# Router logits accumulated in two column groups of the PE array and merged during the turn to token rows

A Trainium2 kernel in Tile, reviewed for correctness before it was run.

## The reference

~~~python
import math
import jax, jax.numpy as jnp
from jax import lax
import numpy as np
D_MODEL = 2048
BATCH = 1
SEQ = 256
DEPTH = 1
MIX_WIDTH = D_MODEL
ATTN_WIDTH = MIX_WIDTH // 2
POOL_WIDTH = MIX_WIDTH - ATTN_WIDTH
N_DIFF_HEADS = 8
DIFF_HEAD_DIM = ATTN_WIDTH // N_DIFF_HEADS // 2
DIFF_V_DIM = 2 * DIFF_HEAD_DIM
POOL_WINDOWS = (2, 4, 8, 16)
N_POOL_GROUPS = len(POOL_WINDOWS)
POOL_GROUP_DIM = POOL_WIDTH // N_POOL_GROUPS
IN_WIDTH = 3 * ATTN_WIDTH + POOL_WIDTH
N_EXPERT_GROUPS = 4
EXPERTS_PER_GROUP = 8
N_EXPERTS = N_EXPERT_GROUPS * EXPERTS_PER_GROUP
TOP_K_FINE = 2
D_FF_EXPERT = D_MODEL // 4
Q_BLOCK = 128
RMS_EPS = 1e-6
NEG_INF = -1e30
kernel_name = "hymba_diffattn_pool_hmoe_block"
def rmsnorm(x, g):
    xf = x.astype(jnp.float32)
    y = xf * lax.rsqrt(jnp.mean(xf * xf, axis=-1, keepdims=True) + RMS_EPS)
    return (y * g.astype(jnp.float32)).astype(x.dtype)
def alibi_slopes(n_heads):
    return jnp.exp2(-8.0 * jnp.arange(1, n_heads + 1, dtype=jnp.float32) / n_heads)
def diff_attention(q, k, v, lam, subln_g, lam_init):
    B, S = q.shape[0], q.shape[1]
    nb = S // Q_BLOCK
    q1 = q[:, :, :, 0].transpose(0, 2, 1, 3)
    q2 = q[:, :, :, 1].transpose(0, 2, 1, 3)
    k1 = k[:, :, :, 0].transpose(0, 2, 1, 3)
    k2 = k[:, :, :, 1].transpose(0, 2, 1, 3)
    vh = v.transpose(0, 2, 1, 3)
    scale = DIFF_HEAD_DIM ** -0.5
    slopes = alibi_slopes(N_DIFF_HEADS)
    key_pos = jnp.arange(S, dtype=jnp.int32)
    def to_blocks(t):
        return t.reshape(B, N_DIFF_HEADS, nb, Q_BLOCK, -1).transpose(2, 0, 1, 3, 4)
    def block(args):
        q1i, q2i, bi = args
        qpos = bi * Q_BLOCK + jnp.arange(Q_BLOCK, dtype=jnp.int32)
        dist = qpos[:, None] - key_pos[None, :]
        bias = jnp.where(dist[None] >= 0,
                         -slopes[:, None, None] * dist[None].astype(jnp.float32),
                         NEG_INF)
        s1 = jnp.einsum('bhqd,bhkd->bhqk', q1i, k1).astype(jnp.float32) * scale + bias
        s2 = jnp.einsum('bhqd,bhkd->bhqk', q2i, k2).astype(jnp.float32) * scale + bias
        a = jax.nn.softmax(s1, axis=-1) - lam * jax.nn.softmax(s2, axis=-1)
        return jnp.einsum('bhqk,bhkv->bhqv', a.astype(vh.dtype), vh)
    out = lax.map(block, (to_blocks(q1), to_blocks(q2), jnp.arange(nb, dtype=jnp.int32)))
    out = out.transpose(1, 2, 0, 3, 4).reshape(B, N_DIFF_HEADS, S, DIFF_V_DIM)
    out = rmsnorm(out, subln_g) * (1.0 - lam_init)
    return out.transpose(0, 2, 1, 3).reshape(B, S, ATTN_WIDTH)
def pool_mixer(u, pool_w, pool_scale):
    B, S = u.shape[0], u.shape[1]
    ug = u.reshape(B, S, N_POOL_GROUPS, POOL_GROUP_DIM)
    pos = jnp.arange(S, dtype=jnp.int32)
    outs = []
    for gi, w in enumerate(POOL_WINDOWS):
        ch = ug[:, :, gi, :].astype(jnp.float32)
        csum = jnp.pad(jnp.cumsum(ch, axis=1), ((0, 0), (1, 0), (0, 0)))
        lag = jnp.pad(csum, ((0, 0), (w - 1, 0), (0, 0)))[:, :S]
        count = jnp.minimum(pos + 1, w).astype(jnp.float32)
        mean = (csum[:, 1:] - lag) / count[None, :, None]
        outs.append(mean - ch)
    pooled = jnp.stack(outs, axis=2).astype(u.dtype)
    mixed = jnp.einsum('bsgc,gce->bsge', pooled, pool_w)
    return mixed.reshape(B, S, POOL_WIDTH) * pool_scale
def hierarchical_moe(xn, w_coarse, b_coarse, w_fine, b_fine, w_gate, w_up, w_down):
    B, S, D = xn.shape
    T = B * S
    xt = xn.reshape(T, D)
    tok = jnp.arange(T, dtype=jnp.int32)
    coarse = jnp.einsum('td,dg->tg', xt, w_coarse).astype(jnp.float32) + b_coarse.astype(jnp.float32)
    gsel = jnp.argmax(coarse, axis=-1)
    p_group = jax.nn.softmax(coarse, axis=-1)[tok, gsel]
    fine = jnp.einsum('td,gde->tge', xt, w_fine).astype(jnp.float32) + b_fine.astype(jnp.float32)[None]
    fine_sel = fine[tok, gsel]
    top_v, top_i = lax.top_k(fine_sel, TOP_K_FINE)
    wts = jax.nn.softmax(top_v, axis=-1) * p_group[:, None]
    eidx = gsel[:, None] * EXPERTS_PER_GROUP + top_i
    combine = jnp.sum(jax.nn.one_hot(eidx, N_EXPERTS, dtype=jnp.float32) * wts[..., None], axis=1)
    combine = combine.astype(xn.dtype)
    y = jnp.zeros((T, D), dtype=xn.dtype)
    for g in range(N_EXPERT_GROUPS):
        sl = slice(g * EXPERTS_PER_GROUP, (g + 1) * EXPERTS_PER_GROUP)
        hg = jnp.einsum('td,edf->tef', xt, w_gate[sl])
        hu = jnp.einsum('td,edf->tef', xt, w_up[sl])
        h = jax.nn.silu(hg) * hu * combine[:, sl, None]
        y = y + jnp.einsum('tef,efd->td', h, w_down[sl])
    return y.reshape(B, S, D)
def setup_inputs(seed: int = 0) -> dict:
    key = jax.random.key(seed)
    ks = jax.random.split(key, 20)
    f32 = jnp.float32
    L, D = DEPTH, D_MODEL
    def nrm(k, shape, scale):
        return jax.random.normal(k, shape, f32) * scale
    return {
        "x": jax.random.normal(ks[0], (BATCH, SEQ, D), f32),
        "norm1_g": 1.0 + nrm(ks[1], (L, D), 0.02),
        "w_in": nrm(ks[2], (L, D, IN_WIDTH), D ** -0.5),
        "lambda_q1": nrm(ks[3], (L, DIFF_HEAD_DIM), 0.1),
        "lambda_k1": nrm(ks[4], (L, DIFF_HEAD_DIM), 0.1),
        "lambda_q2": nrm(ks[5], (L, DIFF_HEAD_DIM), 0.1),
        "lambda_k2": nrm(ks[6], (L, DIFF_HEAD_DIM), 0.1),
        "subln_g": 1.0 + nrm(ks[7], (L, DIFF_V_DIM), 0.02),
        "pool_w": nrm(ks[8], (L, N_POOL_GROUPS, POOL_GROUP_DIM, POOL_GROUP_DIM), POOL_GROUP_DIM ** -0.5),
        "pool_scale": 1.0 + nrm(ks[9], (L, POOL_WIDTH), 0.1),
        "w_out": nrm(ks[10], (L, MIX_WIDTH, D), MIX_WIDTH ** -0.5),
        "norm2_g": 1.0 + nrm(ks[11], (L, D), 0.02),
        "w_coarse": nrm(ks[12], (L, D, N_EXPERT_GROUPS), D ** -0.5),
        "b_coarse": nrm(ks[13], (L, N_EXPERT_GROUPS), 0.01),
        "w_fine": nrm(ks[14], (L, N_EXPERT_GROUPS, D, EXPERTS_PER_GROUP), D ** -0.5),
        "b_fine": nrm(ks[15], (L, N_EXPERT_GROUPS, EXPERTS_PER_GROUP), 0.01),
        "w_gate": nrm(ks[16], (L, N_EXPERTS, D, D_FF_EXPERT), D ** -0.5),
        "w_up": nrm(ks[17], (L, N_EXPERTS, D, D_FF_EXPERT), D ** -0.5),
        "w_down": nrm(ks[18], (L, N_EXPERTS, D_FF_EXPERT, D), D_FF_EXPERT ** -0.5),
        "final_norm_g": 1.0 + nrm(ks[19], (D,), 0.02),
    }
def reference(x, norm1_g, w_in, lambda_q1, lambda_k1, lambda_q2, lambda_k2, subln_g,
              pool_w, pool_scale, w_out, norm2_g, w_coarse, b_coarse, w_fine, b_fine,
              w_gate, w_up, w_down, final_norm_g):
    B, S, D = x.shape
    h = x
    for l in range(DEPTH):
        lam_init = 0.8 - 0.6 * math.exp(-0.3 * l)
        xn = rmsnorm(h, norm1_g[l])
        proj = jnp.einsum('bsd,de->bse', xn, w_in[l])
        q = proj[..., :ATTN_WIDTH].reshape(B, S, N_DIFF_HEADS, 2, DIFF_HEAD_DIM)
        k = proj[..., ATTN_WIDTH:2 * ATTN_WIDTH].reshape(B, S, N_DIFF_HEADS, 2, DIFF_HEAD_DIM)
        v = proj[..., 2 * ATTN_WIDTH:3 * ATTN_WIDTH].reshape(B, S, N_DIFF_HEADS, DIFF_V_DIM)
        u = proj[..., 3 * ATTN_WIDTH:]
        lam = (jnp.exp(jnp.sum(lambda_q1[l].astype(jnp.float32) * lambda_k1[l].astype(jnp.float32)))
               - jnp.exp(jnp.sum(lambda_q2[l].astype(jnp.float32) * lambda_k2[l].astype(jnp.float32)))
               + lam_init)
        attn_out = diff_attention(q, k, v, lam, subln_g[l], lam_init)
        pool_out = pool_mixer(u, pool_w[l], pool_scale[l])
        mixed = jnp.concatenate([attn_out, pool_out], axis=-1)
        h = h + jnp.einsum('bsm,md->bsd', mixed, w_out[l])
        hn = rmsnorm(h, norm2_g[l])
        h = h + hierarchical_moe(hn, w_coarse[l], b_coarse[l], w_fine[l], b_fine[l],
                                 w_gate[l], w_up[l], w_down[l])
    return rmsnorm(h, final_norm_g)
_drawn_inputs = setup_inputs
def setup_inputs(seed=0):
    import zlib
    import numpy as np
    out = dict(_drawn_inputs(seed))
    spreads = {}
    factors = {'lambda_q2': 54.732,
     'subln_g': 3.14,
     'b_coarse': 30.129,
     'b_fine': 13.991,
     'final_norm_g': 8.466,
     'norm2_g': 3.24}
    for name, (base, spread) in spreads.items():
        noise = np.random.default_rng([zlib.crc32(name.encode()), seed]).standard_normal(out[name].shape)
        drawn = base * np.exp(spread * noise) if base else spread * noise
        out[name] = __import__('jax').numpy.asarray(drawn.astype(out[name].dtype))
    for name, factor in factors.items():
        out[name] = (out[name] * factor).astype(out[name].dtype)
    return out
~~~

## The kernel before

This version passed the check below.

Parts that the change does not touch are left out, as marked.

~~~python
import math
from contextlib import ExitStack
import concourse.bass as bass
import concourse.tile as tile
from concourse import mybir
from concourse.masks import make_identity
from concourse._compat import with_exitstack
F32 = mybir.dt.float32
F32R = mybir.dt.float32r
BF16 = mybir.dt.bfloat16
I32 = mybir.dt.int32
AF = mybir.ActivationFunctionType
OP = mybir.AluOpType
AX = mybir.AxisListType
P = 128
T = 2
S = 256
D = 2048
KT = D // P
NCK = 512
NH = 8
HD = 64
VD = 128
NG = 4
EG = 8
NE = NG * EG
FF = 512
NR = NG + NE
C = 32
EB = P // C
EPS = 1e-6
GU_ORDER = ([(h, m) for h in range(2) for m in range(2)], [(h, m) for m in range(2) for h in range(2)])
WINDOWS = (2, 4, 8, 16)
LAM_INIT = 0.8 - 0.6 * math.exp(-0.3 * 0)
N1, N2, N3 = 4, 3, 1
UN = 4096
AHEAD = 3
@with_exitstack
def hybrid_block(ctx: ExitStack, tc: tile.TileContext, x, xT, par, lam4d, rbias, w_in, pool_w, w_out, w_out_b,
                 w_gate, w_up, w_down, out):
    nc = tc.nc
    SB = lambda name, side, bufs=1: tc.tile_pool(name=name, bufs=bufs, side=side, reuse_waits="tile")
# ... lines 43 to 48 left out
    def PS(name):
        return psum.enter_context(tc.tile_pool(name=name, bufs=4, space=bass.MemoryType.PSUM, reuse_waits="tile"))
# ... lines 51 to 53 left out
    def bank(name):
        return psB.tile([P, 512], F32, tag="b", name=name)
    def wunit(name):
        return wpool.tile([P, UN], F32, tag="w", name=name, bufs=N1)
    pv = const.tile([P, 4 * KT + KT * NR + 9], F32, name="par")
# ... lines 59 to 81 left out
    for j in range(4):
        xr = front.tile([P, 4, S], F32, tag="t4", name=f"xraw{j}", bufs=4)
# ... lines 84 to 96 left out
    for t in range(T):
        nc.sync.dma_start(xt[t], xv[t])
    nc.sync.dma_start(pv[:, KT:], par[:, KT:])
    lam4 = front.tile([P, 4, HD], F32, name="lam4")
    nc.sync.dma_start(lam4, lam4d[None].to_broadcast([P, 4, HD]))
    rb = const.tile([P, NR], F32, name="rb")
    nc.sync.dma_start(rb, rbias.to_broadcast([P, NR]))
    ones_b = const.tile([P, P], BF16, name="ones_b")
    nc.vector.memset(ones_b, 1.0)
    zero_b = front.tile([P, NCK], BF16, tag="k1", name="zero_b")
    nc.vector.memset(zero_b, 0.0)
    def keep_warm(rhs, n, name, stands=None):
        pw_ = bank(name)
        for _ in range(n):
            nc.tensor.matmul(pw_[:, 0:rhs.shape[-1]], ones_b if stands is None else stands, rhs, start=True, stop=True)
    keep_warm(zero_b, 10, "warm0")
    nc.scalar.activation(const.tile([P, 1], F32, tag="root", name="exp0", bufs=2), ones_b[:, 0:1], AF.Exp)
    ident = const.tile([P, P], F32, name="ident")
    make_identity(nc, ident)
    ip = front.tile([P, 3 * P], I32, name="ip")
    negd = front.tile([P, 3 * P], F32, name="negd")
    nc.gpsimd.iota(ip[:, 0:P], pattern=[[1, P]], base=0, channel_multiplier=-1)
    nc.gpsimd.iota(ip[:, P:3 * P], pattern=[[1, 2 * P]], base=-P, channel_multiplier=-1)
    nc.vector.tensor_copy(negd, ip)
    for s in (slice(0, P), slice(2 * P, 3 * P)):
        nc.gpsimd.affine_select(out=negd[:, s], in_=negd[:, s], compare_op=OP.is_ge, fill=-1e33,
                                base=0, pattern=[[-1, P]], channel_multiplier=1)
    ones = const.tile([P, P], F32, name="ones")
    nc.vector.memset(ones, 1.0)
    tri_b = const.tile([P, P], BF16, name="tri_b")
    nc.vector.tensor_scalar(tri_b, ip[:, 0:P], 0.0, None, op0=OP.is_ge)
    iota_s = const.tile([P, EB, C], F32, name="iota_s")
    nc.gpsimd.iota(iota_s, pattern=[[0, EB], [1, C]], base=1, channel_multiplier=0,
                   allow_small_or_imprecise_dtypes=True)
    low = const.tile([P, EG, EG], F32, name="low")
    nc.vector.memset(low, 0.0)
    for i in range(1, EG):
        nc.vector.memset(low[:, i, 0:i], 1.0)
    iota_m = const.tile([P, NG], F32, name="iota_m")
    nc.gpsimd.iota(iota_m, pattern=[[1, NG]], base=-NG, channel_multiplier=0,
                   allow_small_or_imprecise_dtypes=True)
    sel = const.tile([P, C], F32, name="sel")
    nc.vector.tensor_add(sel, ident[:, 0:C], ident[:, C:2 * C])
    nc.vector.tensor_add(sel, sel, ident[:, 2 * C:3 * C])
    nc.vector.tensor_add(sel, sel, ident[:, 3 * C:4 * C])
    def rsqrt(pool, dst, ssq, n, tag):
        shp = list(ssq.shape)
        a = pool.tile(shp, F32, tag=tag + "a", name=tag + "a")
        nc.vector.tensor_scalar(a, ssq, 1.0 / n, EPS, op0=OP.mult, op1=OP.add)
        h = pool.tile(shp, I32, tag=tag + "h", name=tag + "h")
        nc.vector.tensor_scalar(h, a.bitcast(I32), 1, None, op0=OP.logical_shift_right)
        nc.vector.tensor_scalar(dst.bitcast(I32), h, -1.0, float(0x5F3759DF), op0=OP.mult, op1=OP.add)
        q = pool.tile(shp, F32, tag=tag + "q", name=tag + "q")
# ... lines 150 to 153 left out
    def rsqrt_of(dst, a, tag):
        q = const.tile(list(a.shape), F32, tag=tag + "q", name=tag + "q", bufs=2)
# ... lines 156 to 161 left out
    def load_root(after):
        nc.scalar.activation(const.tile([P, 1], F32, tag="root", name="root", bufs=2), after, AF.Sqrt, scale=0.0)
    xhi = [front.tile([P, 8, S], F32R, name=f"xhi{i}") for i in range(2)]
    xlo = [front.tile([P, 8, S], F32R, name=f"xlo{i}") for i in range(2)]
# ... lines 166 to 170 left out
    mhi = [mpool.tile([P, 8, S], F32R, tag="m", name=f"mhi{i}", bufs=4) for i in range(2)]
    mlo = [mpool.tile([P, 8, S], F32R, tag="m", name=f"mlo{i}", bufs=4) for i in range(2)]
# ... lines 173 to 176 left out
    def split(s_):
# ... lines 178 to 182 left out
        hi, lo = (stage.tile([P, NCK], F32R, tag=n, name=f"{n}{s_}", bufs=AHEAD + 1)
                  .rearrange("p (k n) -> p k n", k=k) for n in ("whi", "wlo"))
        w = u[:, i * k:i * k + k, :]
        nc.scalar.copy(hi, w)
        nc.vector.tensor_sub(lo, w, hi.bitcast(F32))
        parts[s_] = hi, lo
    def multiply(s_):
        c, jj, i = steps[s_]
        whi, wlo = parts.pop(s_)
        ks, n = whi.shape[1:]
        first, last = s_ == start[c], s_ == start[c + 1] - 1
        if first:
            accs[c] = [psA.tile([P, NCK], F32, tag="acc", name=f"acc{c}_{t}")[:, 0:n] for t in range(2)]
        for kk in range(ks):
            k = (4 * orders[c][jj] + i) * ks + kk
            st, sp = first and kk == 0, last and kk == ks - 1
            ahi, alo = ((v[k // 8][:, k % 8, :] for v in (xhi, xlo)) if c < 8 else
                        (v[k // 8][:, k % 8, :] for v in (mhi, mlo)))
            if c < 2 or c >= 8:
                for t in range(T):
                    tp = slice(t * P, (t + 1) * P)
                    nc.tensor.matmul(accs[c][t], ahi[:, tp], whi[:, kk, :], start=st, stop=False)
                    nc.tensor.matmul(accs[c][t], ahi[:, tp], wlo[:, kk, :], start=False, stop=False)
                    nc.tensor.matmul(accs[c][t], alo[:, tp], whi[:, kk, :], start=False, stop=sp)
            else:
                for ct in range(4):
                    o = accs[c][ct // 2][:, ct % 2 * S:ct % 2 * S + S]
                    wh, wl = whi[:, kk, ct * P:(ct + 1) * P], wlo[:, kk, ct * P:(ct + 1) * P]
                    for l, r, b, e in ((wh, ahi, st and ct % 2 == 0, False), (wh, alo, False, False),
                                       (wl, ahi, False, sp)):
                        nc.tensor.matmul(o, l, r, start=b, stop=e, skip_group_check=True)
    along = [[] for _ in range(len(steps) + 1)]
    def at(step):
# ... lines 216 to 219 left out
    ssq1 = const.tile([P, T], F32, tag="ss", name="ssq1")
    ssq1p = const.tile([P, T, 4], F32, tag="ssq", name="ssq1p")
    rstd1 = const.tile([P, T], F32, tag="rstd", name="rstd1")
    rrow = front.tile([P, S], F32, name="rrow")
    rrow2 = rrow[:, None, :].to_broadcast([P, 2, S])
    nlam = const.tile([P, 1], F32, name="nlam")
    inv = front.tile([P, 16], F32, name="inv")
    def x_squares(t):
        for n in range(4):
            cs = slice(n * NCK, (n + 1) * NCK)
            nc.scalar.activation(xt[t][:, cs], xt[t][:, cs], AF.Square, accum_out=ssq1p[:, t, n:n + 1])
    at(24)(lambda: x_squares(0))
    at(26)(lambda: x_squares(1))
    @at(28)
    def _():
        nc.vector.tensor_reduce(ssq1, ssq1p, axis=AX.X, op=OP.add)
        rsqrt(const, rstd1, ssq1, D, "n")
        dg = front.tile([P, T, P], F32, tag="k1", name="dg")
        for t in range(T):
            nc.vector.tensor_scalar(dg[:, t, :], ident, rstd1[:, t:t + 1], None, op0=OP.mult)
        evac_v(0)
        @at(32)
        def _():
            prr = bank("prr")
            nc.tensor.matmul(prr[:, 0:S], ones, dg.rearrange("p t s -> p (t s)"), start=True, stop=True)
            nc.vector.tensor_copy(rrow, prr[:, 0:S])
    vt = front.tile([P, T, 8 * VD], F32, name="vt")
# ... lines 247 to 252 left out
    def _():
        lj, ls = lam4[:, 0::2, :], const.tile([P, 2], F32, name="ls")
# ... lines 255 to 259 left out
        nc.vector.tensor_scalar(sg, sg, 1.0 - LAM_INIT, None, op0=OP.mult)
        nc.vector.tensor_tensor(wr, wr, g2c[:, :, None].to_broadcast([P, KT, NR]), op=OP.mult)
        nc.gpsimd.iota(inv, pattern=[[1, 16]], base=1, channel_multiplier=0, allow_small_or_imprecise_dtypes=True)
        nc.vector.reciprocal(inv, inv)
    rng = (slice(0, P), slice(P, 3 * P))
    qk, heads, sums = {}, {}, {}
    def evac_qk(c, i):
        d = qk[c, i] = front.tile([P, 4, S], F32, tag="t4", name=f"{'qk'[i]}{c}", bufs=4)
# ... lines 268 to 274 left out
    def scores(h):
        c = h // 4
        if h % 4 == 0:
            heads[c] = front.tile([P, 4, T, VD], F32, tag="t4", name=f"o{c}", bufs=4)
            sums[c] = front.tile([P, 4, T], F32, tag="ss", name=f"ss{c}", bufs=2)
        q, k = (qk[c, i][:, h % 4, :] for i in range(2))
        s = front.tile([P, 2, 3 * P], F32, tag="s", name=f"s{h}", bufs=2)
        sc = [bank(f"sc{h}_{c}") for c in range(2)]
        for ts, ss, ks in ((slice(0, P), slice(0, P), slice(0, P)), (slice(P, 3 * P), slice(P, S), slice(0, S))):
            for c in range(2):
                r = slice(c * HD, (c + 1) * HD)
                nc.tensor.matmul(sc[c][:, ts], q[r, ss], k[r, ks], start=True, stop=True)
        for c in range(2):
            nc.vector.scalar_tensor_tensor(s[:, c, :], negd, 2.0 ** (-8.0 * (h + 1) / NH),
                                           sc[c][:, 0:3 * P], op0=OP.mult, op1=OP.add)
        nm = front.tile([P, 2, 2], F32, tag="nm", name=f"nm{h}", bufs=2)
        sm = front.tile([P, 2, 2], F32, tag="sm", name=f"sm{h}", bufs=2)
        for t in range(T):
            nc.vector.tensor_reduce(nm[:, t, :], s[:, :, rng[t]], axis=AX.X, op=OP.max, negate=True)
        for t in range(T):
            for c in range(2):
# ... lines 296 to 304 left out
    def turn(h):
        s = qk.pop(("s", h))
        pa = bank(f"pa{h}")
        for i in range(3):
            nc.tensor.transpose(pa[:, i * P:(i + 1) * P], s[:, 0, i * P:(i + 1) * P], ident)
        aT = qk["a", h] = front.tile([P, 3 * P], F32, tag="aT", name=f"aT{h}", bufs=2)
        nc.scalar.copy(aT, pa[:, 0:3 * P])
    def values(h):
        aT, o, ss = qk.pop(("a", h)), heads[h // 4][:, h % 4], sums[h // 4][:, h % 4, :]
        po = bank(f"po{h}").rearrange("p (t n) -> p t n", t=4)
        hc = slice(h * VD, (h + 1) * VD)
        nc.tensor.matmul(po[:, 0, :], aT[:, 0:P], vt[:, 0, hc], start=True, stop=True)
        nc.tensor.matmul(po[:, 1, :], aT[:, P:2 * P], vt[:, 0, hc], start=True, stop=False)
        nc.tensor.matmul(po[:, 1, :], aT[:, 2 * P:3 * P], vt[:, 1, hc], start=False, stop=True)
        nc.vector.tensor_copy(o, po[:, 0:T, :])
        sq = front.tile([P, VD], F32, tag="sq", name=f"sq{h}", bufs=2)
# ... lines 321 to 327 left out
    def sub_norm(c):
        rs = front.tile([P, 4, T], F32, tag="rs", name=f"rs{c}", bufs=2)
        rsqrt(front, rs, sums[c], VD, "sub")
        nc.vector.tensor_tensor(heads[c], heads[c], rs[:, :, :, None].to_broadcast([P, 4, T, VD]), op=OP.mult)
    def heads_out(c):
        for i in range(4):
            pm = bank(f"pm{c}{i}")
            for t in range(T):
                nc.tensor.transpose(pm[:, t * P:(t + 1) * P], heads[c][:, i, t, :], ident)
            put_mixed(4 * c + i, pm[:, 0:S], sg)
    for c in range(2):
# ... lines 339 to 349 left out
    def windows(gi):
        w, acc = WINDOWS[gi], accs[6 + gi // 2][gi % 2]
        ug = front.tile([P, 2, 16 + S], F32, tag="ug", name=f"ug{gi}", bufs=2)
# ... lines 353 to 355 left out
        while n < w:
            lo = 16 - (w - 2 * n)
            nxt = front.tile([P, 2, 16 + S], F32, tag="win", name=f"win{gi}_{n}", bufs=2)
            nc.vector.tensor_add(nxt[:, :, lo:], cur[:, :, lo:], cur[:, :, lo - n:16 + S - n])
            cur, n = nxt, 2 * n
        pd = pools[gi] = front.tile([P, 2, S], F32, tag="pd", name=f"pd{gi}", bufs=2)
# ... lines 362 to 365 left out
    def pool_out(gi):
        pd = pools.pop(gi)
        pp = bank(f"pp{gi}").rearrange("p (e s) -> p e s", e=2)
        for et in range(2):
# ... lines 370 to 380 left out
    for gi in range(4):
        at(start[7 + gi // 2] + 2 * (gi % 2))(lambda gi=gi: windows(gi))
        at(start[7 + gi // 2] + 6 + 2 * (gi % 2))(lambda gi=gi: pool_out(gi))
    ht, lgp, xb = [], [], {}
    back = None
    cols = [(n * NCK, NCK) for n in range(3)] + [(3 * NCK + n * NCK // 2, NCK // 2) for n in range(2)]
    ssq2 = const.tile([P, T, 5], F32, name="ssq2")
    def load_x(n):
        c0, cn = cols[n]
        for t in range(T):
            xb[n, t] = back.tile([P, NCK], F32, tag="eo" + "hl"[t], name=f"xb{n}{t}", bufs=1)[:, 0:cn]
            nc.gpsimd.dma_start(xb[n, t], xv[t][:, c0:c0 + cn])
    def by_rows(t, n):
        c0, cn = cols[n]
        return ht[t].rearrange("s k p -> s p k")[:, c0 // KT:(c0 + cn) // KT, :]
    def keep_h(n):
        for t in range(T):
            nc.scalar.copy(by_rows(t, n), xb[n, t].rearrange("s (p k) -> s p k", k=KT))
    def residual(n):
        if n == 0:
            lgp.append(bank("lgp"))
        for t in range(T):
            h, acc = xb[n, t], accs[8 + n][t]
            nc.vector.tensor_add(h, h, acc)
            if t and n == 4:
                nc.vector.scalar_tensor_tensor(acc, h, 1.0, h, op0=OP.mult, op1=OP.mult,
                                               accum_out=ssq2[:, t, n:n + 1])
            else:
                nc.scalar.activation(acc, h, AF.Square, accum_out=ssq2[:, t, n:n + 1])
    ss2 = const.tile([P, T], F32, name="ss2")
    @at(start[12] + 4)
    def _():
        nc.vector.tensor_reduce(ss2, ssq2[:, :, 0:4], axis=AX.X, op=OP.add)
        nc.vector.tensor_scalar(ss2, ss2, 1.0 / D, EPS, op0=OP.mult, op1=OP.add)
        load_root(ss2[:, 0:1])
    hTs = {}
    def turn_h(n):
        half = cols[n][1] // P // 2
        for i in range(2):
            pt = bank(f"hTp{n}{i}").rearrange("p (k t s) -> p k t s", k=2, t=T)[:, 0:half]
            for t in range(T):
                for kk in range(half):
                    c0 = (half * i + kk) * P
                    nc.tensor.transpose(pt[:, kk, t, :], xb[n, t][:, c0:c0 + P], ident)
            hT = hTs[n, i] = back.tile([P, 2, T, P], F32, tag=f"part{i}", name=f"hT{n}{i}", bufs=1)[:, 0:half]
            (nc.scalar.copy if i else nc.vector.tensor_copy)(hT, pt)
    def logits(n):
        c0, cn = cols[n]
        half = cn // P // 2
        for i in range(2):
            hT = hTs.pop((n, i))
            for kk in range(half):
                k = c0 // P + half * i + kk
                nc.tensor.matmul(lgp[0][0:NR, 0:S], wr[:, k, :], hT[:, kk].rearrange("p t s -> p (t s)"),
                                 start=(k == 0), stop=(k == KT - 1))
    for n in range(4):
        at(start[9 + n])(lambda n=n: residual(n))
        at(start[9 + n] + 2)(lambda n=n: turn_h(n))
        at(start[9 + n] + 3)(lambda n=n: keep_h(n))
        at(start[9 + n] + 4)(lambda n=n: (logits(n), load_x(n + 1)))
    for s_ in range(AHEAD):
        split_x(s_)
        split(s_)
    for s_ in range(len(steps)):
        if s_ + AHEAD < KT:
            split_x(s_ + AHEAD)
        if s_ + AHEAD < len(steps):
            split(s_ + AHEAD)
        if s_ == start[8] + 12:
            right.close()
            back = right.enter_context(SB("back", "right"))
            for t in range(T):
                ht.append(back.tile([P, KT, P], F32, name=f"h{t}"))
            load_x(0)
        for f in along[s_]:
            f()
        multiply(s_)
    residual(4)
    turn_h(4)
    logits(4)
    nc.vector.scalar_tensor_tensor(ss2, ssq2[:, :, 4], 1.0 / D, ss2, op0=OP.mult, op1=OP.add)
    rstd2 = const.tile([P, T], F32, name="rstd2")
    root2 = rsqrt_of(rstd2, ss2, "n2")
    hot = back.tile([P, NCK // 2], BF16, tag="hot", name="hot", bufs=1)
    nc.scalar.copy(hot, xb[4, 0])
    keep_warm(hot, 8, "warm1")
    lgT = back.tile([P, T, P], F32, tag="bk", name="lgT", bufs=2)[0:NR]
    pl = bank("pl").rearrange("p (t c) -> p t c", t=T)
    turned = nc.scalar.copy(lgT.rearrange("p t s -> p (t s)"), lgp[0][0:NR, 0:S])
    for t in range(T):
        plt = nc.tensor.transpose(pl[:, t, 0:NR], lgT[:, t, :], ident[0:NR, 0:NR])
    with tc.issue_after(plt.ins):
        keep_warm(hot, 34, "warm11")
    lg = const.tile([P, T, NR], F32, name="lg")
    for t in range(T):
        nc.vector.scalar_tensor_tensor(lg[:, t, :], pl[:, t, 0:NR], rstd2[:, t:t + 1], rb,
                                       op0=OP.mult, op1=OP.add)
    with tc.issue_after(turned.ins):
        keep_h(4)
    left.close()
    psum.close()
    stage2 = left.enter_context(SB("stage2", "left"))
    psA, psB = PS("psA2"), PS("psB2")
    def small(name, *shape):
        return const.tile([P, *shape], F32, name=name)
    coarse = lg[:, :, 0:NG]
    fine = lg[:, :, NG:].rearrange("p t (g e) -> p t g e", g=NG)
    ohg, cm, cat = small("ohg", T, NG), small("cm", T), small("cat", T)
    nc.vector.tensor_reduce(cm, coarse, axis=AX.X, op=OP.max)
    for t in range(T):
        nc.vector.scalar_tensor_tensor(ohg[:, t, :], coarse[:, t, :], cm[:, t:t + 1], iota_m,
                                       op0=OP.is_equal, op1=OP.mult)
    nc.vector.tensor_reduce(cat, ohg, axis=AX.X, op=OP.min)
    nc.vector.tensor_tensor(ohg, iota_m[:, None, :].to_broadcast([P, T, NG]),
                            cat[:, :, None].to_broadcast([P, T, NG]), op=OP.is_equal)
    fp, fs = small("fp", T, NG, EG), small("fs", T, EG)
    nc.vector.tensor_mul(fp, fine, ohg[:, :, :, None].to_broadcast([P, T, NG, EG]))
    nc.vector.tensor_reduce(fs, fp.rearrange("p t g e -> p t e g"), axis=AX.X, op=OP.add)
    gt, eq = small("gt", T, EG, EG), small("eq", T, EG, EG)
    rank, sel8 = small("rank", T, EG), small("sel8", T, EG)
    other = fs[:, :, None, :].to_broadcast([P, T, EG, EG])
    own = fs[:, :, :, None].to_broadcast([P, T, EG, EG])
    nc.vector.tensor_tensor(eq, other, own, op=OP.is_equal)
    nc.vector.tensor_tensor(gt, other, own, op=OP.is_gt)
    nc.vector.tensor_mul(eq, eq, low[:, None].to_broadcast([P, T, EG, EG]))
    nc.vector.tensor_add(gt, gt, eq)
    nc.vector.tensor_reduce(rank, gt, axis=AX.X, op=OP.add)
    msk = const.tile([P, T, NG, EG], BF16, name="msk")
    ohg_b = ohg[:, :, :, None].to_broadcast([P, T, NG, EG])
    nc.vector.tensor_scalar(sel8, rank, 2.0, None, op0=OP.is_lt)
    nc.vector.tensor_tensor(msk, ohg_b, sel8[:, :, None, :].to_broadcast([P, T, NG, EG]), op=OP.mult)
    mskf = msk.rearrange("p t g e -> p t (g e)")
    pos = bank("pos")
    nc.tensor.matmul(pos[:, 0:NE], tri_b, mskf[:, 0, :], start=True, stop=True)
    nc.tensor.matmul(pos[:, NE:2 * NE], ones_b, mskf[:, 0, :], start=True, stop=False)
    nc.tensor.matmul(pos[:, NE:2 * NE], tri_b, mskf[:, 1, :], start=False, stop=True)
    slot = small("slot", T, NE)
    nc.vector.tensor_tensor(slot, pos[:, 0:2 * NE].rearrange("p (t e) -> p t e", t=T), mskf, op=OP.mult)
    gate_v = w_gate[0].rearrange("e (p k) f -> e p k f", k=KT)
    up_v = w_up[0].rearrange("e (p k) f -> e p k f", k=KT)
    down_v = w_down[0].rearrange("e (p k) n -> e p k n", k=4)
    ring = ["b"] * N2 + ["w"] * N1 + ["s"] * N3
    nth = [0]
    def unit(name):
        r = ring[nth[0] % len(ring)]
        nth[0] += 1
        pool, bufs = {"b": (back, N2), "w": (wpool, N1), "s": (stage2, N3)}[r]
        return pool.tile([P, UN], F32, tag=r, name=name, bufs=bufs)
    def single(name, own):
        return back.tile([P, D], F32, tag="b1", name=name, bufs=1) if own else \
            mpool.tile([P, D], F32, tag="m", name=name, bufs=4)
    def load_expert(e):
# ... lines 533 to 545 left out
        if e < 2:
            for f in range(2):
                ds.append(single(f"wd{e}_{f}", e and f == 0))
                nc.sync.dma_start(ds[-1], down_v[e, :, f, :])
        if e < NE - 1:
# ... lines 551 to 561 left out
    def gather(b):
        oh = back.tile([P, T, EB, C], F32, tag="oh", name=f"oh{b}", bufs=2)
        last_oh = nc.vector.tensor_tensor(
            oh, slot[:, :, b * EB:(b + 1) * EB, None].to_broadcast([P, T, EB, C]),
            iota_s[:, None].to_broadcast([P, T, EB, C]), op=OP.is_equal)
        xe = mpool.tile([P, KT, P], F32, tag="m", name=f"xe{b}", bufs=4)
        def step(k4):
            pg_ = bank(f"pg{b}_{k4}")
            for kk in range(4):
                for t in range(T):
                    nc.tensor.matmul(pg_[:, kk * P:(kk + 1) * P], ht[t][:, 4 * k4 + kk, :],
                                     oh[:, t].rearrange("p e s -> p (e s)"), start=(t == 0), stop=(t == T - 1))
            nc.vector.tensor_tensor(xe[:, 4 * k4:4 * k4 + 4, :], pg_.rearrange("p (k s) -> p k s", k=4),
                                    g2[:, 4 * k4:4 * k4 + 4, None].to_broadcast([P, 4, P]), op=OP.mult)
        return xe, step, last_oh
    def expert_in(e, xe, gu, rs, step=None):
        i = e % EB
        acc = [psA.tile([P, 512], F32, tag="acc", name=f"gu{e}{m}") for m in range(2)]
        for h, m in GU_ORDER[e == NE - 1]:
            for j in (2 * h, 2 * h + 1):
                if step and m == 0:
                    step(j)
                for kk in range(4):
                    nc.tensor.matmul(acc[m][C * kk:C * (kk + 1), :], xe[:, 4 * j + kk, i * C:(i + 1) * C],
                                     gu[m][j][:, kk, :], start=(j == 0), stop=(j == 3))
        hT = bank(f"hT{e}").rearrange("p (m f s) -> p m f s", m=4, f=4)
        for m in range(2):
            part = back.tile([P, FF], F32, tag=f"part{m}", name=f"part{m}_{e}", bufs=1)
            o, a = part.rearrange("s (k p) -> s k p", k=4), acc[m].rearrange("s (p k) -> s k p", k=4)
            if e == NE - 1 and m:
                keep_warm(gu[m][3][:, 3, 0:P], 3, "warm21", ones)
            if m == 0 or e == NE - 1:
# ... lines 594 to 596 left out
            for f in range(4):
                nc.tensor.matmul(hT[:, m, f, :], part[:, f * P:(f + 1) * P], sel, start=True, stop=True)
        if e == NE - 1:
            keep_warm(part[:, 0:P], 3, "warm22", ones)
        hs = back.tile([P, 4, C], F32, tag="hs", name=f"hs{e}", bufs=2)
        nc.scalar.activation(hs, hT[:, 0], AF.Silu)
        nc.vector.tensor_mul(hs, hs, hT[:, 1])
        return hs
    def way_back(e):
        pb = bank(f"pb{e}")
        last = e == NE - 1
        rep = back.tile([P, T, P], F32, tag="rep", name=f"rep{e}", bufs=1)
        for t in range(T):
            nc.vector.tensor_scalar(rep[:, t], iota_s.rearrange("p a s -> p (a s)"), slot[:, t, e:e + 1],
                                    None, op0=OP.is_equal)
            if not last:
                nc.tensor.transpose(pb[:, t * P:(t + 1) * P], rep[:, t], ident)
        for t in range(T):
            nc.tensor.matmul(pb[:, S:S + 2], rep[:, t], cwr[:, t, e:NE + 1:NE - e], start=(t == 0), stop=(t == T - 1))
        ws_ = back.tile([P, 2], F32, tag="ws", name=f"ws{e}", bufs=2)
# ... lines 617 to 622 left out
        bk = back.tile([P, T, P], F32R, tag="bk", name=f"bk{e}", bufs=2)
        nc.vector.tensor_copy(bk, pb[:, 0:S].rearrange("p (t s) -> p t s", t=T))
        nc.vector.tensor_copy(ws_, pb[:, S:S + 2])
        return bk, ws_[:, 0:1], ws_[:, 1:2]
    def products(e, hs, ds):
        pd = bank(f"pd{e}")
        for f in range(4):
            for n in range(4):
                nc.tensor.matmul(pd[C * n:C * (n + 1), :], hs[:, f, :], ds[f][:, n * NCK:(n + 1) * NCK],
                                 start=(f == 0), stop=(f == 3))
            if e == NE - 1 and f < 3:
                keep_warm(ds[f][:, 0:P], 4, f"warm3{f}", ones)
        return pd
    def expert_out(e, hs, ds, bk, ws_):
        pd = products(e, hs, ds)
        eo = hi, lo = [back.tile([P, NCK], F32R, tag="eo" + v, name=f"eo{v}{e}", bufs=1) for v in "hl"]
        nc.scalar.activation(hi, pd, AF.Copy, scale=ws_)
        nc.vector.scalar_tensor_tensor(lo, pd, ws_, hi.bitcast(F32), op0=OP.mult, op1=OP.subtract)
        for t in range(T):
            for n in range(4):
                ps = bank(f"py{e}_{t}{n}")
                rows = slice(C * n, C * (n + 1))
                for i in range(2):
                    nc.tensor.matmul(ps, bk[rows, t, :], eo[i][rows, :], start=(i == 0), stop=(i == 1))
                cs = slice(n * NCK, (n + 1) * NCK)
                if e:
                    nc.vector.tensor_add(y[t][:, cs], y[t][:, cs], ps)
                else:
                    v = [a.rearrange("s (p k) -> s p k", k=KT) for a in (y[t][:, cs], ps)]
                    nc.vector.tensor_add(v[0], ht[t].rearrange("s k p -> s p k")[:, 32 * n:32 * n + 32, :], v[1])
    def overflow(hnT, wts):
        kcnt = const.tile([P, 1], F32, name="kcnt")
        cwo = const.tile([P, T, NE], F32, name="cwo")
        iota_e = const.tile([P, NE], F32, name="iota_e")
        pick = const.tile([P, NE], F32, name="pick")
        ccol = const.tile([P, 1], F32, name="ccol")
        nc.gpsimd.iota(iota_e, pattern=[[1, NE]], base=0, channel_multiplier=0,
                       allow_small_or_imprecise_dtypes=True)
        nc.vector.tensor_scalar(cwo, slot, float(C), None, op0=OP.is_gt)
        nc.vector.tensor_mul(cwo, cwo, cwf)
        for t in range(T):
            dgr = back.tile([P, T, P], F32, tag="rep", name=f"dgr{t}", bufs=1)[:, 0]
            nc.vector.tensor_scalar(dgr, ident, rstd2[:, t:t + 1], None, op0=OP.mult)
            for k4 in range(4):
                pt = bank(f"hnp{t}{k4}")
                for kk in range(4):
                    nc.tensor.matmul(pt[:, kk * P:(kk + 1) * P], ht[t][:, 4 * k4 + kk, :], dgr,
                                     start=True, stop=True)
                nc.vector.tensor_tensor(hnT[:, 4 * k4:4 * k4 + 4, :], pt.rearrange("p (k s) -> p k s", k=4),
                                        g2[:, 4 * k4:4 * k4 + 4, None].to_broadcast([P, 4, P]), op=OP.mult)
            nc.vector.memset(kcnt, 0.0)
            with tc.For_i(0, NE, 1) as e:
                acc = [psA.tile([P, 512], F32, tag="acc", name=f"og{t}{m}") for m in range(2)]
                for m, v in enumerate((gate_v, up_v)):
                    for k in range(KT):
                        wt = wts[:, 2 * m + k % 2, :]
                        nc.gpsimd.dma_start(wt, v[bass.ds(e, 1), :, k, :].rearrange("o p f -> (o p) f"))
                        for f in range(4):
                            nc.tensor.matmul(acc[m][:, f * P:(f + 1) * P], wt[:, f::4], hnT[:, k, :],
                                             start=(k == 0 and f == 0), stop=(k == KT - 1), skip_group_check=True)
                hs = back.tile([P, FF], F32, tag="eoh", name=f"ohs{t}", bufs=1)
                nc.scalar.activation(hs, acc[0], AF.Silu)
                nc.vector.tensor_mul(hs, hs, acc[1])
                nc.vector.tensor_scalar(pick, iota_e, kcnt, None, op0=OP.is_equal)
                nc.vector.tensor_mul(pick, pick, cwo[:, t, :])
                nc.vector.tensor_reduce(ccol, pick, axis=AX.X, op=OP.add)
                nc.vector.tensor_scalar(kcnt, kcnt, 1.0, None, op0=OP.add)
                for n in range(4):
                    cs = slice(n * NCK, (n + 1) * NCK)
                    po = bank(f"opo{t}{n}")
                    for f in range(4):
                        wt = wts[:, f, :]
                        nc.gpsimd.dma_start(wt, down_v[bass.ds(e, 1), :, f, cs].rearrange("o p f -> (o p) f"))
                        nc.tensor.matmul(po, hs[:, f * P:(f + 1) * P], wt, start=(f == 0), stop=(f == 3))
                    nc.vector.scalar_tensor_tensor(y[t][:, cs], po, ccol, y[t][:, cs], op0=OP.mult, op1=OP.add)
    ws = {0: load_expert(0)}
    xe, step, routed = gather(0)
    keep_warm(hot, 18, "warm2")
    y = [mpool.tile([P, D], F32, tag="m", name=f"y{t}", bufs=4) for t in range(T)]
    def weigh():
# ... lines 703 to 722 left out
        most_i = const.tile([P, 1], I32, name="most_i")
# ... lines 724 to 732 left out
    tok4 = const.tile([P, T], F32, name="tok4")
    nc.gpsimd.iota(tok4, pattern=[[4 * P, T]], base=4, channel_multiplier=4, allow_small_or_imprecise_dtypes=True)
    place = const.tile([P, 1], F32, name="place")
    quarter = const.tile([P, 1], F32, name="quarter")
    for n in range(4):
        nc.vector.memset(quarter[C * n:C * (n + 1), :], n - 4.0)
    def all_rows(gf, junk):
        ssq3 = const.tile([P, T, 4], F32, tag="ssq", name="ssq3")
        ss3 = const.tile([P, T], F32, tag="ss", name="ss3")
        rstd3 = const.tile([P, T], F32, tag="rstd", name="rstd3")
        for t in range(T):
            for n in range(4):
                ys, acc = y[t][:, n * NCK:(n + 1) * NCK], ssq3[:, t, n:n + 1]
                if t and n < 2:
                    nc.vector.scalar_tensor_tensor(junk[0], ys, 1.0, ys, op0=OP.mult, op1=OP.mult, accum_out=acc)
                else:
# ... lines 749 to 751 left out
        for t in range(T):
            for n in range(4):
                cs = slice(n * NCK, (n + 1) * NCK)
                nc.vector.scalar_tensor_tensor(y[t][:, cs], y[t][:, cs], rstd3[:, t:t + 1], gf[:, cs],
                                               op0=OP.mult, op1=OP.mult)
            nc.sync.dma_start(out[0].rearrange("(t p) d -> t p d", p=P)[t], y[t])
    for e in range(NE):
        if 1 < e + 1 < NE:
            ws[e + 1] = ws.get(e + 1) or load_expert(e + 1)
        if e and e % EB == 0:
            xe, step, _ = gather(e // EB)
            for j in range(4):
                step(j)
        gu, ds = ws.pop(e)
        if e == NE - 1:
            break
        bk, ws_, rs = way_back(e) if e else bk0
        hs = expert_in(e, xe, gu, rs) if e else hs0
        expert_out(e, hs, ds, bk, ws_)
        if e == NE // 2 - 2:
            n_most = nc.values_load(most_i[0:1, 0:1], min_val=0, max_val=S)
            hnT = mpool.tile([P, KT, P], F32, tag="m", name="hnT", bufs=4)
            wts = back.tile([P, 4, FF], F32, tag="b1", name="wts", bufs=1)
            with tc.If(n_most > C):
                overflow(hnT, wts)
        if e == NE - 4:
            gf = mpool.tile([P, D], F32, tag="m", name="gf", bufs=4)
            for n in range(4):
                dgf = back.tile([P, 4, P], F32, tag="part1", name=f"dgf{n}", bufs=1)
                for kk in range(4):
                    nc.vector.tensor_scalar(dgf[:, kk, :], ident, gfc[:, 4 * n + kk:4 * n + kk + 1], None, op0=OP.mult)
                pgf = bank(f"pgf{n}")
                nc.tensor.matmul(pgf, ones, dgf.rearrange("p k s -> p (k s)"), start=True, stop=True)
                nc.scalar.copy(gf[:, n * NCK:(n + 1) * NCK], pgf)
    rows, ws_, rs = way_back(e)
    own = back.tile([P, 4, NCK], F32, tag="b1", name="own", bufs=1)
    yr, gr, z, sq = (own[:, i, :] for i in range(4))
    pr = bank("pr")
    for t in range(T):
        for n in range(4):
            nc.tensor.matmul(pr[C * n:C * (n + 1), :], rows[:, t, C * n:C * (n + 1)], y[t][:, n * NCK:(n + 1) * NCK],
                             start=(t == 0), stop=(t == T - 1))
    nc.scalar.copy(yr, pr)
    for n in range(4):
        nc.scalar.copy(gr[C * n:C * (n + 1), :], gf[C * n:C * (n + 1), n * NCK:(n + 1) * NCK])
    same = back.tile([P, EB, C], F32, tag="oh", name="same", bufs=2)
    for n in range(4):
        nc.vector.tensor_copy(same[:, n, :], sel)
    index = const.tile([P, 1], mybir.dt.uint32, name="index")
    empty = const.tile([P, 1], F32, name="empty")
# ... lines 802 to 804 left out
    all_rows(gf, (z, sq))
    hs = expert_in(e, xe, gu, rs)
    load_root(hs[:, 0, 0:1])
    pd = products(e, hs, ds)
    ssr = const.tile([P, 2], F32, name="ssr")
    for i in range(2):
        cs = slice(i * NCK // 2, (i + 1) * NCK // 2)
        nc.vector.scalar_tensor_tensor(z[:, cs], pd[:, cs], ws_, yr[:, cs], op0=OP.mult, op1=OP.add)
        nc.scalar.activation(sq[:, cs], z[:, cs], AF.Square, accum_out=ssr[:, i:i + 1])
# ... lines 814 to 816 left out
    ms = const.tile([P, 1], F32, name="ms")
    rr = const.tile([P, 1], F32, name="rr")
# ... lines 819 to 824 left out
_OUTS = [((1, 256, 2048), 'float32')]
# ... lines 826 to 848 left out
def kernel(**inputs):
# ... lines 850 to 856 left out
    for name, a in _layout(inputs).items():
        a = _np.ascontiguousarray(a)
        arrays[f"in_{name}_dram"] = a
        args.append(nc.dram_tensor(f"in_{name}_dram", a.shape, _mybir.dt.from_np(a.dtype), kind="ExternalInput").ap())
    for i, (shape, dtype) in enumerate(_OUTS):
        dt = _mybir.dt.from_np(_np.dtype(dtype))
        args.append(nc.dram_tensor(f"out_{i}_dram", shape, dt, kind="ExternalOutput").ap())
# ... lines 864 to 869 left out
~~~

## The change

The 16 contraction chunks of the router logits are divided between two column groups of the PE array, so that two matmuls with 36 output rows each can run side by side into partitions 0–35 and 64–99 of one PSUM bank. Both partial sums are copied to a zero-filled `lgT`, one by the vector engine and one by the scalar engine. A matmul against `pick`, which holds two stacked identities, then turns the logits to token rows and adds the halves in the same pass. `lgT` and `pick` are prepared early, while the output projection still runs, to keep them off the critical path.

~~~diff
--- before.py
+++ after.py
@@ -426,14 +426,14 @@
             (nc.scalar.copy if i else nc.vector.tensor_copy)(hT, pt)
     def logits(n):
         c0, cn = cols[n]
         half = cn // P // 2
-        for i in range(2):
-            hT = hTs.pop((n, i))
-            for kk in range(half):
-                k = c0 // P + half * i + kk
-                nc.tensor.matmul(lgp[0][0:NR, 0:S], wr[:, k, :], hT[:, kk].rearrange("p t s -> p (t s)"),
-                                 start=(k == 0), stop=(k == KT - 1))
+        hT = [hTs.pop((n, i)) for i in range(2)]
+        for kk in range(half):
+            for i in range(2):
+                nc.tensor.matmul(lgp[0][64 * i:64 * i + NR, 0:S], wr[:, c0 // P + half * i + kk, :],
+                                 hT[i][:, kk].rearrange("p t s -> p (t s)"),
+                                 start=(n == 0 and kk == 0), stop=(n == 4))
     for n in range(4):
         at(start[9 + n])(lambda n=n: residual(n))
         at(start[9 + n] + 2)(lambda n=n: turn_h(n))
         at(start[9 + n] + 3)(lambda n=n: keep_h(n))
@@ -451,8 +451,12 @@
             back = right.enter_context(SB("back", "right"))
             for t in range(T):
                 ht.append(back.tile([P, KT, P], F32, name=f"h{t}"))
             load_x(0)
+            lgT = back.tile([P, T, P], F32, tag="bk", name="lgT", bufs=2)
+            nc.vector.memset(lgT, 0.0)
+            pick = back.tile([P, EB * C], F32, tag="hs", name="pick", bufs=2)[:, 0:NR]
+            nc.vector.tensor_add(pick, ident[:, 0:NR], ident[:, 64:64 + NR])
         for f in along[s_]:
             f()
         multiply(s_)
     residual(4)
@@ -463,13 +467,15 @@
     root2 = rsqrt_of(rstd2, ss2, "n2")
     hot = back.tile([P, NCK // 2], BF16, tag="hot", name="hot", bufs=1)
     nc.scalar.copy(hot, xb[4, 0])
     keep_warm(hot, 8, "warm1")
-    lgT = back.tile([P, T, P], F32, tag="bk", name="lgT", bufs=2)[0:NR]
     pl = bank("pl").rearrange("p (t c) -> p t c", t=T)
-    turned = nc.scalar.copy(lgT.rearrange("p t s -> p (t s)"), lgp[0][0:NR, 0:S])
+    for i in range(2):
+        rows = slice(64 * i, 64 * i + NR)
+        turned = (nc.vector.tensor_copy, nc.scalar.copy)[i](
+            lgT[rows].rearrange("p t s -> p (t s)"), lgp[0][rows, 0:S])
     for t in range(T):
-        plt = nc.tensor.transpose(pl[:, t, 0:NR], lgT[:, t, :], ident[0:NR, 0:NR])
+        plt = nc.tensor.matmul(pl[:, t, 0:NR], lgT[:, t, :], pick, start=True, stop=True)
     with tc.issue_after(plt.ins):
         keep_warm(hot, 34, "warm11")
     lg = const.tile([P, T, NR], F32, name="lg")
     for t in range(T):
~~~

## The check

The check is the build for the chip, then a run in the instruction-level simulator with its race detector on. The run must end, and the outputs must be finite and agree with the reference within bounds. The ways it can end:

A. it passes
B. a data race: two accesses to the same memory (SBUF, PSUM or DRAM) that nothing orders, a PSUM bank conflict among them
C. a semaphore race: a wait that different increments can meet, or an increment or clear that is not ordered with a wait and can change what the wait sees
D. deadlock or hang: instructions wait on each other for ever, whether the build finds the cycle, the simulator stops, or the run times out
E. NaN or inf turns up in an output or on the way
F. wrong values: finite, but they differ from the reference by more than the check allows
G. a read of memory that was never written or still holds another tile's data, or an access out of bounds
H. the build refuses the kernel: no space, an operand or instruction that the hardware rules do not allow, or a check of the builder such as low-precision accumulation
I. the chip stops the program with an error

## The review, before the run

**Coverage of the contraction.** `cols` has three chunks of 512 and two of 256, so `half` is 2, 2, 2, 1, 1.
- The index `c0 // P + half * i + kk` gives k = 0,1 / 2,3 for n=0, then 4,5 / 6,7 and 8,9 / 10,11. After that come 12 / 13 and 14 / 15.
- Each k from 0 to 15 appears once, eight per half. `hT[i][:, kk]` matches `turn_h`, which fills it from `c0 = (half * i + kk) * P`.

**Start and stop.** `start=(n == 0 and kk == 0)` is true once for each `i`. `stop=(n == 4)` is also true once for each `i`, since `half` is 1 there.

**Two open groups in one bank.** This is the first place that could give silently wrong sums.
- The Trainium skill's PSUM page says a first matmul clears the written-bits over the whole bank, but only on the 32-partition quadrants it writes.
- Rows 0–35 round to quadrants 0 and 1; rows 64–99 round to quadrants 2 and 3. Neither start touches the other group.
- `expert_in` and `products` already keep four groups open in one bank on separate quadrants without `skip_group_check`, so the group check accepts this form.

**Array placement.** This deserves the least trust, because the visible code proves column tiles only at 32 rows. A 36-column stationary operand needs a 64-wide column tile, and starts 0 and 64 fit that. The operands are plain F32, as in `expert_in`, where column tiling already works.

**Evacuation.** The vector copy reads bank rows 0–35 and the scalar copy reads rows 64–99.
- Both follow the last logits matmul through tile dependencies.
- Two engines reading one bank could be a conflict, but Tile orders same-bank pairs within a tensor. The quadrants are also disjoint, which the same PSUM page allows.
- The two writes to `lgT` are on disjoint partitions, and both come after the vector memset.
- A 36-partition access from partition 64 stays within 128.

**Uninitialised reads.** The new matmul reads all 128 partitions of `lgT`. Rows 36–63 and 100–127 come from `nc.vector.memset(lgT, 0.0)`, so no NaN enters the sum. PSUM rows that were never written are not read, because both copies use `rows`.

**Merge.** `pick[p, j]` is 1 at p=j and p=64+j, from `ident[:, 0:NR]` and `ident[:, 64:64 + NR]`.
- The result is `pl[s, t, j] = lgT[j, t, s] + lgT[64+j, t, s]`, which is the full logit in the layout that `lg` expects.
- The start for t=1 clears bits but keeps the data of t=0, whose single matmul is complete.
- `sel` in `expert_in` uses the same merge in F32.

**Slots.**
- `lgT` takes the first of two "bk" slots and `bk0` the second. `bk1` waits for the two `pl` matmuls, which depend on nothing in the expert phase.
- `pick` takes the first of two "hs" slots at 128 floats, the same size as `hs`. `hs1` waits for the same matmuls.
- Tags and sizes already existed in `back`, so its total is unchanged.
- Writing these slots at `start[8] + 12` must wait for tiles of the closed `front` pool. The last `pool_out` is traced at `start[8] + 8`, so every wait points backwards and no cycle forms.
- `hT` keeps one buffer per `part{i}`; `logits(n)` is traced before `turn_h(n + 1)`.

**Names and ordering hints.** `pick` inside `overflow` is local and lives in another pool; names already repeat across pools, such as `hT10`. After the loop `turned` is the scalar copy, so `issue_after(turned.ins)` still targets the engine of `keep_h(4)`. `plt` is now a matmul on the same engine as the warm-up matmuls.

**Numerics.** Only the order of an F32 sum changes, by about 1e-7 relative. A routing flip among 256 tokens is very unlikely, and products with 1.0 and 0.0 add no meaningful error.

Chances: A 92%, B 2%, C 0.5%, D 1%, E 0.5%, F 1.5%, G 0.5%, H 2%, I 0%.

Forecast: A.

## The result

The version passed the check. It also gave the right result on a Trainium2 chip.

## An earlier try

An earlier version of this change failed with a data race:

~~~text
PsumBankConflict: PSUM bank conflict (core 0): PE WRITE(pl_3554) and the earlier PE WRITE(pl_3554) both use PSUM bank 7, partitions 0-31, and nothing orders them: the earlier instruction is PE instruction #2022 and engine PE is only synchronized with PE instructions through #2013. PSUM collision: two Tensor Engine matmuls from different row tiles (stationary operands at SBUF partitions 0 and 64, tiling mode 64x128) write the same PSUM bank quadrant (partitions 0-127 and 0-127) without ordering. The PE array runs different row tiles of one tiling mode concurrently; on trn2 this is NRT error 1004 (PSUM_COLLISION) at 4 or more fp32 columns per matmul and silently wrong sums at 1-2 columns. Order the two with a semaphore wait, or put them on different banks. (neuron-cc's scheduler fences such pairs, in a pass concourse does not run; Tile serializes the accesses to each PSUM bank.)
Prior Instruction I-3557 :  PE Matmult wait:S[DVE_49]>=446 out=[dt.float32@pl_3554_set:[[512, 128], [1, 36]]] in=[dt.float32@ident_131_set:[[128, 36], [1, 36]], dt.float32@lgT_3553_set:[[256, 36], [1, 128]]] start_tensor_calc=True stop_tensor_calc=False tile_size=(64, 128) tile_position=(0, 0) 
[cut]
~~~

From that version to this one:

~~~diff
--- before.py
+++ after.py
@@ -446,40 +446,41 @@
             split_x(s_ + AHEAD)
         if s_ + AHEAD < len(steps):
             split(s_ + AHEAD)
         if s_ == start[8] + 12:
             right.close()
             back = right.enter_context(SB("back", "right"))
             for t in range(T):
                 ht.append(back.tile([P, KT, P], F32, name=f"h{t}"))
             load_x(0)
+            lgT = back.tile([P, T, P], F32, tag="bk", name="lgT", bufs=2)
+            nc.vector.memset(lgT, 0.0)
+            pick = back.tile([P, EB * C], F32, tag="hs", name="pick", bufs=2)[:, 0:NR]
+            nc.vector.tensor_add(pick, ident[:, 0:NR], ident[:, 64:64 + NR])
         for f in along[s_]:
             f()
         multiply(s_)
     residual(4)
     turn_h(4)
     logits(4)
     nc.vector.scalar_tensor_tensor(ss2, ssq2[:, :, 4], 1.0 / D, ss2, op0=OP.mult, op1=OP.add)
     rstd2 = const.tile([P, T], F32, name="rstd2")
     root2 = rsqrt_of(rstd2, ss2, "n2")
     hot = back.tile([P, NCK // 2], BF16, tag="hot", name="hot", bufs=1)
     nc.scalar.copy(hot, xb[4, 0])
     keep_warm(hot, 8, "warm1")
-    lgT = back.tile([P, T, P], F32, tag="bk", name="lgT", bufs=2)
     pl = bank("pl").rearrange("p (t c) -> p t c", t=T)
     for i in range(2):
         rows = slice(64 * i, 64 * i + NR)
         turned = (nc.vector.tensor_copy, nc.scalar.copy)[i](
             lgT[rows].rearrange("p t s -> p (t s)"), lgp[0][rows, 0:S])
     for t in range(T):
-        for i in range(2):
-            rows = slice(64 * i, 64 * i + NR)
-            plt = nc.tensor.matmul(pl[:, t, 0:NR], lgT[rows, t, :], ident[rows, rows], start=(i == 0), stop=(i == 1))
+        plt = nc.tensor.matmul(pl[:, t, 0:NR], lgT[:, t, :], pick, start=True, stop=True)
     with tc.issue_after(plt.ins):
         keep_warm(hot, 34, "warm11")
     lg = const.tile([P, T, NR], F32, name="lg")
     for t in range(T):
         nc.vector.scalar_tensor_tensor(lg[:, t, :], pl[:, t, 0:NR], rstd2[:, t:t + 1], rb,
                                        op0=OP.mult, op1=OP.add)
     with tc.issue_after(turned.ins):
         keep_h(4)
     left.close()
~~~

## Which parts matter

Each of these was run through the same check:

- the change without its part at lines 430 to 435 (from `for i in range(2):`) of the kernel before: read memory that it had not written, or went out of bounds ("RuntimeError: Attempt to read data for psum tensor lgp_2833 (id: 65) accessed memory that's potentially conflicting with /   - pp2_2695 (line 55, id: 63)")
- the change without its part at lines 467 to 471 (from `lgT = back.tile([P, T, P], F32, tag="bk", name="lgT", bufs=2)[0:NR]`) of the kernel before: gave wrong values ("output 0 (1, 256, 2048): relative error 1.029e+00 (under 2e-2 is asked for); farthest at (0, 1, 1401): -30.002737045288086 for 18.85845184326172")

## Why

**The merge into `pl`.** This place decided between the earlier try and this version. The earlier try ran two matmuls per `t`, with `lgT[rows, t, :]` and `ident[rows, rows]`, for stationary operands at SBUF partitions 0 and 64. Each had 36 contraction rows, so the tool gave them different row tiles in "tiling mode 64x128". Both wrote the same columns of `pl`. The report says the PE array "runs different row tiles of one tiling mode concurrently" and that nothing ordered the two writes. The accumulation flags were in order; the operands' partitions caused the race.

Now `nc.tensor.matmul(pl[:, t, 0:NR], lgT[:, t, :], pick, start=True, stop=True)` contracts over all 128 partitions. There is one matmul per `t`, and both use the whole height of the array, so no two row tiles write the bank. The addition of the halves happens inside the contraction.

**The price of the full contraction.** Rows 36–63 and 100–127 of `lgT` are now read. `nc.vector.memset(lgT, 0.0)` defines them, and `pick` has zeros in those rows. Without the memset, zero weights would not help: the read is refused as unwritten or as another tile's bytes (not run).

**Two groups open in bank `lgp`.** The halves differ in column group, not in row tile: each matmul has 128 contraction rows and writes at `lgp[0][64 * i:64 * i + NR, 0:S]`. The Trainium skill's page "PSUM — Partial Sum Buffer" allows column tiles to access disjoint partitions of one bank at once, and limits a first matmul's clear to the quadrants it writes. Thirty-six rows round to 64 partitions, so the groups own 0–63 and 64–127. An offset of 32 would put rows 32–35 in both groups and make them share quadrant 1 (not run). The earlier try had the same `logits`, and its reported conflict was at `pl`. This version passes, so the pair into `lgp` raised nothing.

**Start flags.** `start=(n == 0 and kk == 0)` is true once for each `i`, and `stop=(n == 4)` is true once because `half` is 1 there. The old `start=(k == 0)` would have left the second group, which begins at k=2, without a first matmul (not run).

**Both halves are needed.** Two runs show how the parts depend on each other.
- With the old `logits` loop, rows 64–99 of `lgp` are never written, yet the scalar copy reads them. The run ended on a read of memory "potentially conflicting with" `pp2_2695`.
- With the old copy and transpose, only rows 0–35 were used. These hold eight of the sixteen chunks, and the output came out finite but wrong, at relative error 1.029e+00.

**Copies and slots.** The vector copy reads rows 0–35 and the scalar copy rows 64–99, which are disjoint quadrants. `lgT` and `pick` take slots of the existing tags "bk" and "hs"; the build and the run ended, so these slots caused no deadlock here.

**Not settled.** No run isolates the early placement of `lgT` and `pick`, the memset, or the gain in time.

## On a chip

The version also gave the right result on a Trainium2 chip, so the column-group accumulation and the merge held there for the inputs used. That the two column groups really overlap and save time rests on nothing shown.

## The review in hindsight

The forecast was right. The steps that carried it were the count of chunks and start flags per group, the quadrant rounding ("Rows 0–35 round to quadrants 0 and 1; rows 64–99 round to quadrants 2 and 3"), and the check that every partition the merge reads is defined.

There is one real gap. The "Merge" section proves the arithmetic and the clearing of bits, but not the concurrency of PE writes to `pl`. The review notes, under "Uninitialised reads", that the new matmul "reads all 128 partitions of `lgT`", but only as a question of uninitialised data. That same fact is what keeps the two `pl` matmuls off different row tiles, and the earlier try failed exactly there. The "Merge" section as written would not have separated the two versions.

The review placed its least trust in the 64-wide column tiles. That was reasonable, since the visible code used column tiles only at 32 rows, but the runs show the sharper risk was in the merge that follows.

## What to carry to other kernels

When a contraction is divided over parts of the PE array, find out for each pair of matmuls whether they differ in row tile or in column group. Different row tiles of one tiling mode that write the same bank and quadrant race unless something orders them, even with correct start and stop flags; full-height matmuls in different column groups may write disjoint quadrants of one bank at the same time. To add partial sums that sit on different partitions, one full-height matmul against stacked identities needs no separate row tiles; check then that every partition it reads holds a written, finite value. Check also that producer and consumer change together: one half left as before can fail loudly as an unwritten read, or silently as half a sum.
